# A change to a kernel

A Trainium2 kernel in raw Bass. Each change is traced through the code before it is run; then its result is given, and at the end why.

## The inputs

From the reference program:

~~~python
D_MODEL = 1024
BATCH = 1
SEQ = 256
DEPTH = 1
GRID_W = 64
CTX_LEN = 256
HEAD_DIM = 64
N_Q_HEADS = 8
N_KV_HEADS = 2
Q_PER_KV = N_Q_HEADS // N_KV_HEADS
ATTN_WIDTH = N_Q_HEADS * HEAD_DIM
KV_WIDTH = N_KV_HEADS * HEAD_DIM
WINDOW = 128
BLOCK = 128
ROPE_BASE = 10000.0
ROPE_PAIRS = HEAD_DIM // 4
CONV_WIDTH = D_MODEL // 2
CONV_K = 3
PEER_HEADS = 8
PEER_KEY_DIM = 256
PEER_N_KEYS = 128
PEER_N_EXPERTS = PEER_N_KEYS * PEER_N_KEYS
PEER_TOPK = 16
PEER_CHUNK = 128
N_MOD = 6
EPS = 1e-6
NEG_INF = -1e30
PROJ_SIZES = (ATTN_WIDTH, KV_WIDTH, KV_WIDTH, CONV_WIDTH, CONV_WIDTH, CONV_WIDTH, D_MODEL, D_MODEL)
PROJ_WIDTH = sum(PROJ_SIZES)
PROJ_SPLITS = tuple(int(s) for s in np.cumsum(PROJ_SIZES)[:-1])
KV_START = ATTN_WIDTH
KV_END = ATTN_WIDTH + 2 * KV_WIDTH
CHUNK = 64
N_META = 16
Q_BLOCK = 128
MLA_HEADS = 8
MLA_Q_RANK = 384
MLA_KV_RANK = 256
MLA_NOPE = 128
MLA_ROPE = 64
MLA_V = 128
ROPE_HALF = MLA_ROPE // 2
ROPE_THETA = 10000.0
GLA_HEADS = 4
GLA_DV = D_MODEL
def setup_inputs(seed=0):
    out = dict(first_inputs(seed))
    for name, value in second_inputs(seed + 1).items():
        if name != "x":
            out[name + "_2"] = value
    return out
def setup_inputs(seed=0):
    import zlib
    import numpy as np
    out = dict(_drawn_inputs(seed))
    spreads = {}
    factors = {'attn_sink': 5.771,
     'mla_q_norm_2': 8.0,
     'mla_kv_norm_2': 7.13,
     'qn_nope_2': 8.0,
     'qn_pe_2': 8.0,
     'kn_nope_2': 8.0,
     'kn_pe_2': 8.0,
     'gla_norm_2': 30.064,
     'gla_b_a_2': 3.889,
     'norm_ffn_2': 8.0}
    for name, (base, spread) in spreads.items():
        noise = np.random.default_rng([zlib.crc32(name.encode()), seed]).standard_normal(out[name].shape)
        drawn = base * np.exp(spread * noise) if base else spread * noise
        out[name] = jnp.asarray(drawn.astype(out[name].dtype))
    for name, factor in factors.items():
        out[name] = (out[name] * factor).astype(out[name].dtype)
    return out
~~~

## The kernel

This version passes the check below. Parts that the changes do not touch are left out, as marked.

~~~python
import math
import numpy as np
import concourse.bass as bass
from concourse import mybir
F32 = mybir.dt.float32
F32R = mybir.dt.float32r
U32 = mybir.dt.uint32
ALU = mybir.AluOpType
ACT = mybir.ActivationFunctionType
AX_X = mybir.AxisListType.X
P = 128
D = 1024
KD = D // P
T = 256
NT = T // P
CTX = 256
META = 16
TM = T + META
EPS = 1e-6
NEG = -1.0e30
HEAD = 64
GROUP = 4
WINDOW = 128
HEADS = 8
# ... lines 25 to 27 left out
LEVELS = 7
RING = 4
UNIT = KD * P
# ... lines 31 to 38 stand in the diff
MOD_ACC = 8
B_STAT = (3, 7)
B_SCORE = (4, 5)
B_PT = 6
# ... lines 43 to 63 left out
    at, n = {}, 0
# ... lines 65 to 80 left out
    ga, gv = w_in[:, 2304:3328], w_in[:, 3328:4352]
# ... lines 82 to 84 left out
    part = lambda i: w2[:, c[i]:c[i + 1]]
# ... lines 86 to 108 left out
    at, n = unit_table()
# ... lines 110 to 121 left out
    at, n = {}, 0
    for key, size in table:
        at[key] = (n, size)
# ... lines 125 to 142 left out
        first = i % (2 * half) < half
# ... lines 144 to 150 left out
        "iota": np.tile(np.arange(P), (P, 1)), "token": np.tile(i[:, None], (1, 64)),
# ... lines 152 to 154 left out
    place = np.where((i % HEAD < 32)[:, None], pos[None, :] // 64, pos[None, :] % 64).astype(f32)
# ... lines 156 to 160 left out
    first = {"rot": rotation(16), "cos": np.cos(angle), "sin": np.sin(angle),
             "mask": mask.transpose(1, 0, 2).reshape(P, -1)}
# ... lines 163 to 184 left out
        self.unit, self.ready, self.pairs, self.rows, self.cols = unit, ready, pairs, rows, cols
        self.engine, self.take = engine, take
        self.start, self.stop = True, True
        self.each = ()
def build(nc, stream, xc, metaT, vectors, common, consts1, consts2, keys1, keys2, w_a2, out):
    units, n_units = unit_table()
    top = [(nc.sbuf_base + 31) // 32 * 8]
    def place(name, shape, dtype=F32, at=None):
        size = math.prod(shape[1:])
        where = top[0] if at is None else at
        t = nc.alloc_sbuf_tensor_at(name, shape, dtype, offset=4 * where)
        if at is None:
            top[0] += (size + 7) // 8 * 8
        return t, where
    ring, _ = place("ring", [P, RING, UNIT])
    resid, _ = place("resid", [P, KD, T])
# ... lines 201 to 206 stand in the diff
    vec_at, n_vec = offsets(VECS)
    con_at, n_con = offsets(CONSTS)
    vec, _ = place("vec", [P, n_vec])
    con, _ = place("con", [P, n_con])
    mod, _ = place("mod", [P, 48, 2])
    scale1, _ = place("scale1", [P, KD, 2])
    scale2, _ = place("scale2", [P, KD])
    small, _ = place("small", [P, 32])
    half_gate, _ = place("half_gate", [P, KD])
# ... lines 216 to 223 stand in the diff
    def v_(name, i=0, n=1):
        a = vec_at[name][0] + i
        return vec[:, a:a + n]
# ... lines 227 to 229 left out
    ident, blk64, iota, ones = c_("ident"), c_("blk64"), c_("iota"), onesbuf[:, :]
# ... lines 231 to 233 left out
        def take(self, *shape):
            n = math.prod(shape)
            a = self.at
            self.at += n
            assert self.at <= self.n, (self.at, self.n)
            ap = self.t[:, a:a + n]
            if len(shape) == 2:
                ap = ap.rearrange("p (a b) -> p a b", a=shape[0])
            if len(shape) == 3:
                ap = ap.rearrange("p (a b c) -> p a b c", a=shape[0], b=shape[1])
            return ap
    gates_dram = {b: nc.dram_tensor(f"gates{b}", (P, P, P), F32, kind="Internal").ap() for b in (1, 2)}
    ps = nc.alloc_psum_tensor("ps", [P, 8, 512], F32)
    sems = {}
    def S(name):
        if name not in sems:
            sems[name] = nc.alloc_semaphore(name)
        return sems[name]
    def wait(eng, name, value):
        if value > 0:
            eng.wait_ge(S(name), value)
# ... lines 255 to 257 left out
    for unit in range(n_units):
# ... lines 259 to 263 left out
    def arrival(unit):
        return ring_full[place_of[unit]], 16 * nth_there[unit]
    def slot(unit):
        p = place_of[unit]
        return ring[:, p, :] if p < RING else s_area[:, (p - RING) * UNIT:(p - RING + 1) * UNIT]
# ... lines 269 to 286 left out
    G1.at = 3 * 2 * HALF
# ... lines 288 to 290 left out
    A2 = Space(arena, P * T)
# ... lines 292 to 297 left out
    hin, n2, sq2 = named("hin", KD, TM), A2.take(KD, TM), A2.take(KD, TM)
    cq_b, cqn, ckv_b, ckvn = named("cq", 3, T), A2.take(3, T), A2.take(2, TM), A2.take(2, TM)
    kpe_raw, kpe_n, kpe_rot = A2.take(TM), A2.take(TM), A2.take(TM)
    qnope, qnope_n = named("qnope", HEADS, T), named("qnope_n", HEADS, T)
    qpe, qpe_rot = named("qpe", 4, T), A2.take(4, T)
# ... lines 303 to 312 left out
    la, lb = G2.take(GLA_HEADS, TM), G2.take(GLA_HEADS, TM)
    silu_g = G2.take(KD, T)
    SA = Space(s_area, NT * HEADS * 2 * P)
# ... lines 316 to 321 stand in the diff
        out = []
        for shape in sizes:
# ... lines 324 to 345 left out
    acts = arena
    K = Space(gbuf, 10240)
# ... lines 348 to 351 left out
    gate_sum = K.take(2, 4)
    K.at = (K.at + 7) // 8 * 8
    picks_pos, _ = place("picks_pos", [P, 64], U32, at=gbuf_at + K.at)
# ... lines 355 to 370 stand in the diff
    def tile(group, unit, ready, pairs, rows, cols, engine, take):
        t = Tile(unit, ready, pairs, rows, cols, engine, take)
        if engine:
            taken[engine] += 1
        t.n, t.seq, t.bank = len(tiles), taken.get(engine, 0), len(tiles) % NPROJ
        tiles.append(t)
        group_of.setdefault(group, []).append(t.n)
    def std_pairs(unit, rhs, k=KD, at=0):
        return [(slot(unit)[:, at + i * P:at + (i + 1) * P], rhs[:, i]) for i in range(k)]
    def take_copy(dst):
        def f(kind, eng, src):
            return eng.copy(dst, src) if kind == "act" else eng.tensor_copy(dst, src)
        return f
    def take_func(dst, func):
        def f(kind, eng, src):
            return eng.activation(dst, src, func)
        return f
    def take_gate(dst):
        def f(kind, eng, src):
            return eng.activation(dst, src, ACT.Tanh, scale=0.5)
        return f
    def take_times(dst, other, scalar=None):
        def f(kind, eng, src):
            if scalar is None:
                return eng.tensor_tensor(dst, src, other, ALU.mult)
            return eng.scalar_tensor_tensor(dst, src, scalar, other, ALU.mult, ALU.mult)
        return f
    MOD_BANKS = (4, 5, 6, 7)
# ... lines 399 to 439 left out
    def v_pairs(u, src, t, n):
        return [(src[:, k, t:t + n], slot(u)[:, k * P:(k + 1) * P]) for k in range(KD)]
# ... lines 442 to 448 left out
        for _ in range((0, 2, 2, 1)[j]):
# ... lines 450 to 463 left out
        def f(kind, eng, src):
            chain(eng.tensor_tensor(z_b[:, i, :], src, gc_b[:, i, :], ALU.mult), eng)
            w = lambda tap: v_("conv_w", tap * 4 + i)
            chain(eng.tensor_scalar(conv_b[:, i, :], z_b[:, i, :], w(1), None, ALU.mult), eng)
            chain(eng.scalar_tensor_tensor(conv_b[:, i, 1:T], z_b[:, i, 0:T - 1], w(0), conv_b[:, i, 1:T],
                                           ALU.mult, ALU.add), eng)
            return eng.scalar_tensor_tensor(conv_b[:, i, 0:T - 1], z_b[:, i, 1:T], w(2), conv_b[:, i, 0:T - 1],
                                            ALU.mult, ALU.add)
# ... lines 472 to 496 left out
        def f(kind, eng, src):
            if n == 0:
                eng.wait_ge(S("taken_act"), sig1_taken)
            return eng.scalar_tensor_tensor(mixed[:, n, :], sga[:, n, :], 1.0, src, ALU.add, ALU.mult)
        return f
    def add_take(dst, gate, tmp):
        def f(kind, eng, src):
            chain(eng.scalar_tensor_tensor(tmp, gate, 1.0, src, ALU.add, ALU.mult), eng)
            return eng.tensor_tensor(dst, dst, tmp, ALU.add)
# ... lines 506 to 523 left out
        def f(kind, eng, src):
            dst = resid[:, n, :]
            if scalar is None:
                return eng.scalar_tensor_tensor(dst, src, 0.5, dst, ALU.mult, ALU.add)
            return eng.scalar_tensor_tensor(dst, src, scalar(n), dst, ALU.mult, ALU.add)
# ... lines 529 to 533 left out
    def group2(key, dst, ready, rhs, n, engine="act", k=KD, per=1, make=take_copy, width=None):
# ... lines 535 to 550 left out
    for i, u in enumerate(units["uq"]):
        for s in range(2):
            m = 2 * i + s
            dst = qnope[:, m, :] if m < HEADS else qpe[:, m - HEADS, :]
# ... lines 555 to 558 left out
    KT2 = [(0, P), (P, P), (T, META)]
    for half, u in enumerate(units["ukv_v"]):
        for t, (a, n) in enumerate(KT2):
# ... lines 562 to 571 stand in the diff
    gates2_taken = taken["act"]
    def wo_mla_take(n):
        def f(kind, eng, src):
            if n == 0:
                eng.wait_ge(S("taken_act"), gates2_taken)
            return eng.scalar_tensor_tensor(mixed2[:, n, :], sgate_a[:, n, :], 1.0, src, ALU.add, ALU.mult)
# ... lines 578 to 598 left out
    def pe_tiles(pe, numbers):
        for n in numbers:
            t = tiles[n]
            pe.wait_ge(S(arrival(t.unit)[0]), arrival(t.unit)[1])
            if t.ready:
                wait(pe, *t.ready)
            before = tiles[n - NPROJ] if n >= NPROJ else t
            if before.engine and n >= NPROJ:
                wait(pe, "taken_" + before.engine, before.seq)
            last = len(t.pairs) - 1
            for i, (lhs, rhs) in enumerate(t.pairs):
                for name in t.each:
                    wait(pe, name, i + 1)
                mm = pe.matmul(ps[0:t.rows, t.bank, 0:t.cols], lhs, rhs, start=(t.start and i == 0),
                               stop=(t.stop and i == last))
            mm.then_inc(S("tile_done"), 1)
    def take_tiles(kind, eng, numbers):
        for n in numbers:
            t = tiles[n]
            for m in weigh_at.get(n, ()):
                weigh_mod(kind, eng, m)
            if t.engine == kind:
                eng.wait_ge(S("tile_done"), n + 1)
                t.take(kind, eng, ps[0:t.rows, t.bank, 0:t.cols]).then_inc(S("taken_" + kind), 1)
# ... lines 623 to 632 stand in the diff
            self.each = each
            self.src = src
# ... lines 635 to 651 left out
        def act(self, eng):
            for r in self.ready:
                wait(eng, *r)
            for k in range(self.steps):
# ... lines 656 to 658 left out
                if self.each:
                    wait(eng, *self.each(k))
                eng.activation(self.squares[:, a, 0:self.cols], self.src[:, a, :], ACT.Square).then_inc(S("norm_squared"), 1)
            for g in range(len(self.groups)):
                eng.wait_ge(S("norm_inverted"), self.g0 + g + 1)
                r = self.root[:, (self.g0 + g) % 2, 0:self.cols]
# ... lines 665 to 670 stand in the diff
            for g, group in enumerate(self.groups):
                wait(eng, "norm_inverted", self.g0 + g - 1)
                bank = B_STAT[(self.g0 + g) % 2]
                for i, k in enumerate(group):
                    if self.each:
                        eng.wait_ge(S("norm_squared"), self.s0 + k + 1)
                    mm = eng.matmul(ps[:, bank, 0:self.cols], self.lhs, self.squares[:, k, 0:self.cols],
                                    start=(i == 0), stop=(i == len(group) - 1))
# ... lines 679 to 684 stand in the diff
                eng.wait_ge(S("norm_summed"), self.g0 + g + 1)
                chain(eng.tensor_scalar(r, ps[:, B_STAT[(self.g0 + g) % 2], 0:self.cols], 1.0 / self.width, EPS,
                                        ALU.mult, ALU.add), eng)
                eng.reciprocal(r, r).then_inc(S("norm_inverted"), 1)
            for r in self.ready:
                wait(eng, *r)
            n = len(self.groups)
            invert(0)
            for g in range(n):
# ... lines 694 to 700 left out
                for k in self.groups[g]:
                    ins = eng.scalar_tensor_tensor(self.dst(k), self.src[:, k, :], self.gain(k), root, ALU.mult, ALU.mult)
                    if self.done_each:
                        ins.then_inc(S(self.done_each), 1)
# ... lines 705 to 735 left out
    def early_hi(act, b, half, table="wq"):
        unit, h = units[f"{table}{b}"][0] + half // 2, halves(b, table) + half
# ... lines 738 to 742 left out
    def early_lo(dve, b, half, table="wq"):
        unit, h = units[f"{table}{b}"][0] + half // 2, halves(b, table) + half
# ... lines 745 to 748 left out
        def f(act, k):
            if k == KD - 2:
                early_hi(act, b, 0)
                early_hi(act, b, 1)
            if k == KD - 1:
                early_hi(act, b, 2)
# ... lines 755 to 757 left out
        def f(dve, root):
            for k in range(KD + ENTER_LAG):
                if k < KD:
                    dve.scalar_tensor_tensor(h_full[:, k, :], resid[:, k, :], gain(k), root, ALU.mult, ALU.mult)\
                       .then_inc(S("peer_in"), 1)
                j = k - ENTER_LAG
                if j < 0:
                    continue
                dve.wait_ge(S("hsplit_hi"), (b - 1) * KD + j + 1)
                hi, lo = hsplit[:, 0, j, :].bitcast(F32), hsplit[:, 1, j, :]
                if b == 1:
                    ins = dve.scalar_tensor_tensor(lo, h_full[:, j, :], mod[:, 24 + j, 0:1], hi, ALU.add, ALU.subtract)
                else:
                    ins = dve.tensor_tensor(lo, h_full[:, j, :], hi, ALU.subtract)
                ins.then_inc(S("hsplit_ready"), 1)
# ... lines 773 to 883 left out
    norm_ckv = Norm(ckv_b, sq2, 2, TM, [[0, 1]], ones, 256, rs2, [("norm_summed", 5)],
                    lambda k: v_("kv_norm", k), dst=lambda k: ckvn[:, k, :], done="ckv_ready")
    kpe3 = kpe_raw.rearrange("p (a t) -> p a t", a=1)
# ... lines 887 to 895 stand in the diff
                    [("o_gla_ready", 4), ("norm_summed", 27)], lambda k: v_("gla_norm", k % 2),
                    dst=lambda k: og_n[:, k, :], done="og_normed")
    ffn_taken = tiles[group_of["w_out"][-1]].seq
    norm_ffn = Norm(resid[:, :, :], sq2, KD, T, [list(range(KD))], ones, D, rs2, [],
                    None, apply=enter_peer(2, lambda k: v_("norm_ffn", k)), before_square=before_square(2),
                    each=lambda k: ("taken_dve", ffn_taken - KD + k + 1))
    rope_count = [0]
    class Rope:
        def __init__(self, items, n, rot, cos, sin, ready, tmp, done, taken=None):
# ... lines 905 to 957 left out
        def __init__(self, items, n_keys, key_tiles, scale, probs, pt, fill, ready, outs, step=None):
# ... lines 959 to 1085 left out
    for h in range(HEADS):
        outs2.append((region(h), attn2[:, h, :]))
        rows = slice((h % 2) * 64, (h % 2) * 64 + 64)
        for t in range(NT):
            q = slice(t * P, (t + 1) * P)
            items2.append(dict(
# ... lines 1092 to 1095 left out
                copy=h if t == NT - 1 else None, wait_out=h - 1))
    att2 = Attention(items2, TM, KT2, 192 ** -0.5, probs2, pt2,
                     pieces([group_of["gate_a"][4:], group_of["gate_b"]], len(items2)),
                     [("kn_ready", 1), ("rope2_ready", 2), ("taken_act", v2_taken)], outs2,
                     step=dict(pe=lambda eng, i: pe_gla_level(eng, i - 1), dve=lambda eng, i: dve_gla_level(eng, i),
                               act=lambda eng, i: act_gla_level(eng, i + 1)))
# ... lines 1102 to 1107 stand in the diff
                pe.wait_ge(S("gla_logit_taken"), 1)
            pe.matmul(ps[:, 4 + h % 3, 0:TM], wa2_b[0:16, h * P:(h + 1) * P], ga_b[0:16, :], start=True,
                      stop=True).then_inc(S("gla_logit"), 1)
    def dve_gla_decay(dve):
        dve.wait_ge(S("taken_act"), ga_taken)
# ... lines 1113 to 1135 left out
        act.activation(lb, lb, ACT.Exp, scale=-1.0).then_inc(S("gla_e"), 1)
        act.wait_ge(S("gla_e"), 1)
        act.activation(lb, lb, ACT.Ln, bias=1.0).then_inc(S("gla_log"), 1)
# ... lines 1139 to 1168 left out
        dist = t * LEVELS + n
# ... lines 1170 to 1183 left out
        src = ps[:, GLA_BANK, :].rearrange("p (h i) -> p h i", h=GLA_HEADS)
# ... lines 1185 to 1187 left out
        ins = dve.tensor_tensor(atmp, src, mask, ALU.mult)
# ... lines 1189 to 1191 left out
    def act_gla_level(act, m):
# ... lines 1193 to 1195 left out
        if n < LEVELS:
# ... lines 1197 to 1199 left out
            act.activation(gd, gd, ACT.Exp, scale=-1.0).then_inc(S("gla_fade"), 1)
    def pe_gla_level(pe, m):
# ... lines 1202 to 1204 left out
        wait(pe, "gla_kept", m)
# ... lines 1206 to 1208 left out
        mm.then_inc(S("gla_pair"), 1)
    def pe_gla_out(pe):
# ... lines 1211 to 1213 left out
        for h in range(GLA_HEADS):
            pe.transpose(ps[0:META, 3, h * P:(h + 1) * P], kdec[0][:, h, :], ident)
        for h in range(GLA_HEADS):
            mm = pe.transpose(ps[:, 6, h * P:(h + 1) * P], kdec[1][:, h, :], ident)
# ... lines 1218 to 1224 stand in the diff
            src = 2 if n == 0 else 0
            for h in range(GLA_HEADS):
                bank = 3 if h < 2 else 7
                mm = pe.matmul(ps[:, bank, (h % 2) * 256:(h % 2 + 1) * 256], kdecT[n][0:rows, h, :],
                               gv[0:rows, src, h * 256:(h + 1) * 256], start=True, stop=True)
            mm.then_inc(S("gla_state"), 1)
# ... lines 1231 to 1233 left out
        for t in range(NT):
            for h in range(GLA_HEADS):
                for e in range(2):
# ... lines 1237 to 1241 left out
                    if x % 4 == 3:
                        mm.then_inc(S("gla_o"), 1)
# ... lines 1244 to 1257 left out
    def act_gla_out(act):
        act.wait_ge(S("gla_turned"), 1)
        act.copy(kdecT[0][0:META, :, :], ps[0:META, 3, :].rearrange("p (h d) -> p h d", h=GLA_HEADS))
        act.copy(kdecT[1], ps[:, 6, :].rearrange("p (h d) -> p h d", h=GLA_HEADS)).then_inc(S("gla_turned_copied"), 1)
# ... lines 1262 to 1273 left out
        return pe.matmul(ps[:, bank, 0:T], w_lo, m_both[:, 0, :], start=False, stop=stop)
    UB = 4
# ... lines 1276 to 1282 stand in the diff
    TAKE_SLOT = 2 * TURN_UNIT + 4
    NQ = 16
    BEFORE = {"wq": 0, "u": NQ, "v": NQ + P}
    PER_BLOCK = NQ + 2 * P
    def halves(b, table):
        return ((b - 1) * PER_BLOCK + BEFORE[table]) * 2
    def banks_freed(b, table):
        return (b - 1) * (NQ + P + 4) + BEFORE[table]
    def peer_pe_scores(pe, b):
        pe.wait_ge(S("u_bank_free"), banks_freed(b, "u") + 4)
        pe.wait_ge(S(f"keys_loaded{b}"), 16)
        for t in range(NT):
            for j in range(16):
                bank = (4 if t == 0 else 0) + j // 4
                mm = pe.matmul(ps[:, bank, (j % 4) * P:(j % 4 + 1) * P],
                               q_area[:, j * T + t * P:j * T + (t + 1) * P], keys_area[:, j, :], start=True, stop=True)
                if j % 4 == 3:
                    mm.then_inc(S("peer_scored"), 1)
    def peer_act_scores(act, b):
        for m in range(8):
            t, n = m // 4, m % 4
# ... lines 1304 to 1310 stand in the diff
            eng.wait_ge(S("u_bank_free"), i * per + (banks_freed(b, table) + s + 1))
        if kind == "act":
            eng.wait_ge(S(arrival(unit)[0]), i * (16 * per // RING) + arrival(unit)[1])
        for half in range(2):
            hslot = (h0 + half) % HLRING
            raw = slot(unit)[:, half * HALF:(half + 1) * HALF]
            if kind == "pe":
                eng.wait_ge(S("split_hi"), i * 2 * per + (h0 + half + 1))
                eng.wait_ge(S("split_lo"), i * 2 * per + (h0 + half + 1))
                for n in range(KD // 2):
# ... lines 1321 to 1325 left out
                    mm = passes(eng, ps[:, s % 4, 0:T], w, m, k == 0, k == KD - 1)
                mm.then_inc(S("split_used"), 1)
            if kind == "act" and 2 * s + half >= ready:
                eng.wait_ge(S("split_used"), i * 2 * per + (h0 + half + HLRING * b - HLRING + 1))
                eng.copy(hl[:, hslot, 0, :], raw).then_inc(S("split_hi"), 1)
            if kind == "dve" and 2 * s + half >= ready:
                eng.wait_ge(S("split_hi"), i * 2 * per + (h0 + half + 1))
                eng.tensor_tensor(hl[:, hslot, 1, :], raw, hl[:, hslot, 0, :].bitcast(F32), ALU.subtract)\
# ... lines 1334 to 1340 stand in the diff
            for s in range(UB):
                u_unit(kind, eng, b, i, s, table=table)
    def load_gelu(act, b):
        act.activation(small[:, 15 + b:16 + b], v_("sink"), ACT.Gelu)
    def take_unit(eng, b, i, s, per=4, table="u"):
        eng.wait_ge(S("split_used"), i * 2 * per + (halves(b, table) + HLRING * b + 2 * s + 2))
        dst, func = (acts, ACT.Gelu) if table == "u" else (q_area, ACT.Copy)
        eng.activation(dst[:, ds(i * (per * T) + s * T, T)], ps[:, s % 4, 0:T], func).then_inc(S("u_bank_free"), 1)
    def topk_part(eng, i, q, n):
        t, h = i // 2, (i % 2) * ITEMS + q
        scores = s_area[:, t * 2048 + h * 256:t * 2048 + (h + 1) * 256]
        at = slice(q * TOPK, q * TOPK + 8)
# ... lines 1353 to 1375 left out
        if n == 6:
            eng.max(best[:, at], keybuf[:, :])
        if n == 7:
            eng.max_index(picks_pos[:, at], best[:, at], keybuf[:, :])
# ... lines 1380 to 1386 stand in the diff
    def lookup_part(eng, b, i, n):
        best = picks_best[:, i, :].rearrange("p (m k) -> p m k", k=TOPK)
        g4 = gates[:, i, :].rearrange("p (m k) -> p m k", k=TOPK)
        row = slice(i % 2 * 64, i % 2 * 64 + 64)
# ... lines 1391 to 1395 left out
        if n == 1:
            eng.tensor_scalar(rank1, pos_f, 1.0 / TOPK, -15.0 / 32, ALU.mult, ALU.add)
            eng.drain()
# ... lines 1399 to 1440 left out
        late = gates[:, 2:4, :].rearrange("p a b -> p (a b)")
# ... lines 1442 to 1444 left out
    def pool_scatter(pool, b):
# ... lines 1446 to 1448 left out
        for i in range(2):
            pool.wait_ge(S("picks_ready"), 2 * (b - 1) + i + 1)
            for head in range(ITEMS):
                wait(pool, "scattered", 16 * sent)
# ... lines 1453 to 1461 left out
    PER_ZERO = P * P // ZEROS // ZERO_PARTS
    def zero_part(eng, b, n):
# ... lines 1464 to 1520 stand in the diff
        at = s % GATE_RING
        dve.wait_ge(S(f"gates_in{at}"), i * 16 + 16 * ((b - 1) * N_IT + s // GATE_RING + 1))
        c = ds(i * (UB * T) + s * T, P)
        dve.tensor_tensor(acts[:, c], acts[:, c], gring[:, at, :], ALU.mult).then_inc(S("gate_applied"), 1)
    def v_loop(kind, eng, b):
        v_first = units[f"v{b}"][0]
        def last_banks(pe):
            for half in range(2):
                for s in (UB - 2, UB - 1):
                    h = halves(b, "v") + 2 * s + half
                    pe.wait_ge(S("split_hi"), (N_IT - 1) * 2 * UB + h + 1)
                    pe.wait_ge(S("split_lo"), (N_IT - 1) * 2 * UB + h + 1)
                for n in range(KD // 2):
                    for s in (UB - 2, UB - 1):
                        hslot = (halves(b, "v") + 2 * s + half) % HLRING
                        w = [hl[:, hslot, x, n * P:(n + 1) * P] for x in range(2)]
                        mm = wide_passes(pe, half * KD // 2 + n, w[0], w[1], csplit[:, s % CRING, :, :], False, s == UB - 1)
# ... lines 1538 to 1547 stand in the diff
                c = ds(i * (UB * T) + s * T, T)
                if kind == "act":
                    eng.wait_ge(S(arrival(unit)[0]), i * 16 + arrival(unit)[1])
                for half in range(2):
                    hslot = (h0 + half) % HLRING
                    part = slice(half * HALF, (half + 1) * HALF)
                    if kind == "act":
                        eng.wait_ge(S("split_used"), i * 2 * UB + (h0 + half + HLRING * b - HLRING + 1))
# ... lines 1556 to 1571 stand in the diff
                            w = [hl[:, hslot, x, n * P:(n + 1) * P] for x in range(2)]
                            mm = wide_passes(eng, half * KD // 2 + n, w[0], w[1], csplit[:, cslot, :, :],
                                             first and s == 0, False)
# ... lines 1575 to 1584 stand in the diff
        if kind == "pe":
            last_banks(eng)
    def peer_pe(pe, b):
        u_unit("pe", pe, b, 0, 0, first=True, table="wq")
        pe.wait_ge(S("peer_in"), KD * b)
        pe.drain().then_inc(S("split_used"), HLRING - EARLY)
# ... lines 1591 to 1597 left out
        u_loop("pe", pe, b, 1, TURN_UNIT // UB)
        for s in range(TURN_UNIT // UB * UB, P):
# ... lines 1600 to 1613 stand in the diff
        enter_act(act, b)
        for s in range(UB):
# ... lines 1616 to 1621 left out
        take_unit(act, b, NQ // UB, -1, table="wq")
        early_hi(act, b, 3, "u")
# ... lines 1624 to 1641 stand in the diff
            u_unit("dve", dve, b, 0, s, table="wq", ready=EARLY)
        u_loop("dve", dve, b, 1, NQ // UB, table="wq")
        for half in range(HLRING):
            early_lo(dve, b, half, "u")
        dve.wait_ge(S("peer_s_copied"), 8 * b)
        def between(n):
            i, step = divmod(n, ROUND_SLOTS)
            if i < ROUNDS and step < ITEMS * ITEM_SLOTS:
                topk_part(dve, i, *divmod(step, ITEM_SLOTS))
            elif i < ROUNDS:
# ... lines 1652 to 1666 stand in the diff
            src = ps[:, k, part * T:(part + 1) * T]
            if b == 1:
# ... lines 1669 to 1671 left out
        for k in range(KD + 1):
            half, n = divmod(k, KD // 2)
            if k < KD:
                if n < KD // 2 - 1:
                    dve.wait_ge(S("bank_final"), (b - 1) * (KD - 2) + half * (KD // 2 - 1) + n + 1)
                else:
                    dve.wait_ge(S("split_used"), used - 2 + 2 * half)
# ... lines 1679 to 1925 left out
~~~

## The check

Each version is built for the chip and then run in the instruction-level simulator with its race detector on. The run must end, and the outputs must be finite and agree with the reference within bounds. A version can fail by a data race, a semaphore race, a deadlock, NaN or inf, wrong values, a read of memory that it has not written, or a refusal by the build. The simulator fills memory that was never written with NaN and refuses most reads of bytes that still belong to an earlier tile.

## Change 1, to the kernel above

~~~diff
--- before.py
+++ after.py
@@ -31,8 +31,11 @@
 HALF = UNIT // 2
 HLRING = 4
 CRING = 4
-GRING = 4
-ACT_HOT = 4
+HOT_RING = 3
+PER_GROUP = 4
+N_GROUPS = P // PER_GROUP
+LATE = 12
+FIRST_LATE = P - LATE
 GATE_RING = 4
 ZEROS = 512
 NPROJ = 3
@@ -201,6 +204,9 @@
     s_area, _ = place("s_area", [P, NT * HEADS * 2 * P])
     arena, _ = place("arena", [P, P * T])
     gbuf, gbuf_at = place("gbuf", [P, 10240])
+    keybuf, _ = place("keybuf", [P, 2 * P])
+    tmpbuf, _ = place("tmpbuf", [P, 2 * P])
+    place("late_rest", [P, 4 * P])
     hl, _ = place("hl", [P, HLRING, 2, HALF], F32R, at=gbuf_at)
     hsplit, _ = place("hsplit", [P, 2, KD, T], F32R, at=gbuf_at + 2 * HLRING * HALF)
     csplit, _ = place("csplit", [P, CRING, 2, T], F32R, at=gbuf_at + 2 * HLRING * HALF + 2 * KD * T)
@@ -216,8 +222,6 @@
     twice_w, _ = place("twice_w", [P, 2, KD])
     onesbuf, _ = place("onesbuf", [P, P])
     topbuf, _ = place("topbuf", [P, 2, TOPK])
-    keybuf, _ = place("keybuf", [P, 2 * P])
-    tmpbuf, _ = place("tmpbuf", [P, 2 * P])
     gring, _ = place("gring", [P, GATE_RING, P])
     zeros, _ = place("zeros", [P, ZEROS])
     assert top[0] * 4 <= nc.sbuf_usable_end, (top[0] * 4, nc.sbuf_usable_end)
@@ -316,6 +320,7 @@
     sgate_a, sgate_b = SA.take(KD, T), SA.take(KD, T)
     gq, gk = A2.take(GLA_HEADS, T), A2.take(GLA_HEADS, TM)
     gv = A2.take(3, D)
+    gv_rows = A2.take(2, TM)
     assert hin.shape[1] * TM >= 4 * GLA_HEADS * P and P == T // 2
     def over(first, *sizes):
         at = arena_at(first)
@@ -355,16 +360,14 @@
     picks_key, _ = place("picks_key", [P, 2, 64], U32, at=gbuf_at + K.at + 64)
     picks_at, _ = place("picks_at", [P, 2, 64], U32, at=gbuf_at + K.at + 192)
     K.take(320)
+    late, _ = place("late", [P, LATE, P], at=gbuf_at + K.at)
+    assert K.at + LATE * P <= 10240 + 8 * P
     hit = s_area[:, 0:64 * TOPK].rearrange("p (c a) -> p c a", a=TOPK)
     KINDS = 5
-    sel = s_area[:, 1024:1024 + KINDS * P].rearrange("p (c t) -> p c t", c=KINDS)
-    hot1 = gbuf[:, 0:GRING * 8 * P].rearrange("p (r t i) -> p r t i", r=GRING, t=8)
-    hot2 = gbuf[:, GRING * 8 * P:2 * GRING * 8 * P].rearrange("p (r t i) -> p r t i", r=GRING, t=8)
     H = Space(s_area, NT * HEADS * 2 * P)
-    H.take(1664)
-    first_rows = [H.take(P) for _ in range(3)]
-    hot_dist = [H.take(ACT_HOT, P) for _ in range(2)]
-    first_rows += [H.take(P) for _ in range(5)]
+    hot1 = H.take(HOT_RING, PER_GROUP, P)
+    hot2 = H.take(HOT_RING, PER_GROUP, P)
+    sel = H.take(KINDS, P)
     tiles = []
     taken = {"act": 0, "dve": 0}
     group_of = {}
@@ -562,10 +565,16 @@
             pairs = [(ckvn[:, k, a:a + n], slot(u)[:, k * 512:(k + 1) * 512]) for k in range(2)]
             tile("ukv_v", u, None, pairs, n, 512, "act", take_copy(v2[0:n, t, half * 512:(half + 1) * 512]))
     v2_taken = taken["act"]
+    def gv_take(i):
+        def f(kind, eng, src):
+            wait(eng, "gv_turned", i - 1)
+            return eng.copy(gv_rows[:, i % 2, :], src)
+        return f
+    gv_tile, gv_seq = [], []
     for i, u in enumerate(units["gv"]):
-        for t, (a, n) in enumerate(KT2):
-            tile("gv", u, None, v_pairs(u, n2, a, n), n, P, "act", take_copy(gv[0:n, t, i * P:(i + 1) * P]))
-    gv_taken = taken["act"]
+        tile("gv", u, None, std_pairs(u, n2), P, TM, "act", gv_take(i))
+        gv_tile.append(len(tiles) - 1)
+        gv_seq.append(taken["act"])
     group2("gg", silu_g, None, nT, T, make=lambda d: take_func(d, ACT.Silu))
     group2("gate_a", sgate_a, None, nT, T, make=take_gate)
     group2("gate_b", sgate_b, None, nT, T, make=take_gate)
@@ -623,10 +632,40 @@
     def pieces(group, parts):
         n = group_of[group] if isinstance(group, str) else [m for g in group for m in g]
         return [n[len(n) * i // parts:len(n) * (i + 1) // parts] for i in range(parts)]
+    GV_GROUPS = ((0,), (1,), (), (2,), (3,), (), (4,), (5,), (), (6,), (7,), ())
+    GV_HALF = 4
+    def pe_gv_turn(pe, i):
+        pe.wait_ge(S("taken_act"), gv_seq[i])
+        if i == GV_HALF:
+            pe.wait_ge(S("gv_kept"), 1)
+        for t, (a, n) in enumerate(KT2):
+            mm = pe.transpose(ps[0:n, 4 + t, i % GV_HALF * P:(i % GV_HALF + 1) * P], gv_rows[:, i % 2, a:a + n], ident)
+        mm.then_inc(S("gv_turned"), 1)
+    def act_gv_keep(act, half):
+        act.wait_ge(S("gv_turned"), GV_HALF * (half + 1))
+        for t, (a, n) in enumerate(KT2):
+            ins = act.copy(gv[0:n, t, half * 512:(half + 1) * 512], ps[0:n, 4 + t, :])
+        ins.then_inc(S("gv_kept"), 1)
+    def gv_fill(kind, eng, g):
+        for i in GV_GROUPS[g]:
+            if kind == "pe":
+                pe_tiles(eng, gv_tile[i:i + 1])
+                if i:
+                    pe_gv_turn(eng, i - 1)
+            else:
+                take_tiles("act", eng, gv_tile[i:i + 1])
+                if i == GV_HALF:
+                    act_gv_keep(eng, 0)
+        if g == len(GV_GROUPS) - 1:
+            if kind == "pe":
+                pe_gv_turn(eng, len(gv_tile) - 1)
+            else:
+                act_gv_keep(eng, 1)
     norm_count = [0, 0, 0]
     class Norm:
         def __init__(self, src, squares, n, cols, groups, lhs, width, root, ready, gain, dst=None, done=None, apply=None, fill=None,
-                     each=None, done_each=None, before_square=None):
+                     each=None, done_each=None, before_square=None, beside=None):
+            self.beside = beside
             self.before_square = before_square
             self.fill = fill
             self.done_each = done_each
@@ -665,6 +704,8 @@
                 eng.sqrt(r, r).then_inc(S("norm_rooted"), 1)
                 if self.fill:
                     take_tiles("act", eng, self.fill[g])
+                if self.beside:
+                    self.beside("act", eng, g)
         def pe(self, eng):
             if not self.each:
                 eng.wait_ge(S("norm_squared"), self.s0 + 1)
@@ -679,6 +720,8 @@
                 mm.then_inc(S("norm_summed"), 1)
                 if self.fill:
                     pe_tiles(eng, self.fill[g])
+                if self.beside:
+                    self.beside("pe", eng, g)
         def dve(self, eng):
             def invert(g):
                 r = self.root[:, (self.g0 + g) % 2, 0:self.cols]
@@ -887,9 +930,9 @@
     norm_kpe = Norm(kpe3, sq2, 1, TM, [[0]], blk64, 64, rs2, [("norm_summed", 6)],
                     lambda k: v_("kn_pe"), dst=lambda k: kpe_n, done="kpe_ready")
     norm_qn = Norm(qnope, sq2, HEADS, T, flat_groups(HEADS), ones, P, rs2, [("taken_act", uq_taken), ("norm_summed", 7)],
-                   lambda k: v_("qn_nope"), dst=lambda k: qnope_n[:, k, :], done="qn_ready", fill=pieces("gv", 12)[:HEADS])
+                   lambda k: v_("qn_nope"), dst=lambda k: qnope_n[:, k, :], done="qn_ready", beside=gv_fill)
     norm_qpe = Norm(qpe, sq2, 4, T, flat_groups(4), blk64, 64, rs2, [("norm_summed", 15)],
-                    lambda k: v_("qn_pe"), dst=lambda k: qpe[:, k, :], done="qpe_ready", fill=pieces("gv", 12)[HEADS:])
+                    lambda k: v_("qn_pe"), dst=lambda k: qpe[:, k, :], done="qpe_ready", beside=lambda kind, eng, g: gv_fill(kind, eng, HEADS + g))
     norm_kn = Norm(knope, sq2, HEADS, TM, flat_groups(HEADS), ones, P, rs2, [("taken_act", uk_taken), ("norm_summed", 19)],
                    lambda k: v_("kn_nope"), dst=lambda k: knope_n[:, k, :], done="kn_ready", fill=pieces([group_of["gg"][4:], group_of["gate_a"][:4]], HEADS))
     norm_gla = Norm(o_gla, sq2, KD, T, [[2 * h, 2 * h + 1] for h in range(GLA_HEADS)], ones, 256, rs2,
@@ -1102,6 +1145,7 @@
     GLA_BANK = 3
     def pe_gla_decay(pe):
         pe.wait_ge(S("taken_act"), ga_taken)
+        pe.wait_ge(S("gv_kept"), 2)
         pe.wait_ge(S("wa2_loaded"), 16)
         for h in range(GLA_HEADS):
             if h == 3:
@@ -1218,7 +1262,7 @@
         mm.then_inc(S("gla_turned"), 1)
         pe_tiles(pe, group_of["wo_mla"][1:2])
         pe.wait_ge(S("gla_turned_copied"), 1)
-        pe.wait_ge(S("taken_act"), gv_taken)
+        pe.wait_ge(S("gv_kept"), 2)
         pe.wait_ge(S("norm_inverted"), 27)
         for n in range(2):
             rows = META if n == 0 else P
@@ -1276,7 +1320,7 @@
     N_IT = P // UB
     ITEMS = 4
     ROUNDS = NT * HEADS // ITEMS
-    ITEM_SLOTS, LOOK_SLOTS = 10, 18
+    ITEM_SLOTS, LOOK_SLOTS = 9, 18
     ROUND_SLOTS = ITEMS * ITEM_SLOTS + LOOK_SLOTS
     EXP_LAG = 2
     TURN_UNIT = ROUNDS * ROUND_SLOTS // 2 + 1
@@ -1304,7 +1348,7 @@
             act.wait_ge(S("peer_scored"), (b - 1) * 8 + m + 1)
             act.copy(s_area[:, t * 2048 + n * 512:t * 2048 + (n + 1) * 512],
                      ps[:, (4 if t == 0 else 0) + n, :]).then_inc(S("peer_s_copied"), 1)
-    def u_unit(kind, eng, b, i, s, per=4, extra=None, first=False, table="u", ready=0):
+    def u_unit(kind, eng, b, i, s, per=4, extra=None, first=False, table="u", ready=0, take=True):
         unit = units[f"{table}{b}"][0] + s
         h0 = halves(b, table) + 2 * s
         if kind == "pe":
@@ -1334,7 +1378,7 @@
                    .then_inc(S("split_lo"), 1)
             if kind == "dve" and extra:
                 extra(2 * s + half)
-        if kind == "act" and not (first and s < 2):
+        if kind == "act" and take and not (first and s < 2):
             take_unit(eng, b, i, s - 2, per, table)
     def u_loop(kind, eng, b, it0, it1, table="u"):
         with eng.Fori(it0, it1) as i:
@@ -1380,7 +1424,7 @@
             eng.match_replace(tmpbuf[:, :], best[:, at], keybuf[:, :], NEG)
         if n == 8:
             eng.max(best[:, at8], tmpbuf[:, :])
-        if n == 9:
+            eng.drain()
             eng.max_index(picks_pos[:, at8], best[:, at8], tmpbuf[:, :])
         eng.drain()
     ROUND = 1.5 * 2.0 ** 23
@@ -1464,57 +1508,70 @@
         rows = gates_dram[b].rearrange("j i t -> j (i t)")[:, n * PER_ZERO * ZEROS:(n + 1) * PER_ZERO * ZEROS]
         wide = zeros[:, :].rearrange("p (o n) -> p o n", o=1).broadcast_to([P, PER_ZERO, ZEROS])
         eng.dma_start(rows.rearrange("j (o n) -> j o n", o=PER_ZERO), wide).then_inc(S(f"zeroed{b}"), 16)
-    NG = P // 8
-    HOT_AHEAD = 2
+    FIRST_STEP = FIRST_LATE - 1
+    STEPS = LATE
+    def groups_of(step):
+        return [g for g in range(N_GROUPS) if g * STEPS // N_GROUPS == step]
+    def on_act(g):
+        return 1 + g % 2
     def base(b):
-        return (b - 1) * (NG + GRING)
-    def dve_hots(dve, b, g, slot_):
-        if g < 2:
-            dve.wait_ge(S("split_used"), halves(b, "u") + HLRING * b + 2 * P - 3 + g)
-        else:
-            dve.wait_ge(S("e_ready"), base(b) + g + 1)
-        c = slice(g * 8, g * 8 + 8)
-        dve.tensor_tensor(hot1[:, slot_, :, :], sel[:, 0, c].rearrange("p (t o) -> p t o", o=1).broadcast_to([P, 8, P]),
-                          iota.rearrange("p (o i) -> p o i", o=1).broadcast_to([P, 8, P]), ALU.is_equal)
-        if g == 1:
-            dve.wait_ge(S("e_ready"), base(b) + g + 1)
-        for t in range(ACT_HOT, 8):
-            ins = dve.tensor_scalar(hot2_row(g, t), iota, sel[:, 1, g * 8 + t:g * 8 + t + 1],
-                                    sel[:, 2, g * 8 + t:g * 8 + t + 1], ALU.is_equal, ALU.mult)
+        return (b - 1) * N_GROUPS
+    def hot_slot_free(eng, b, g):
+        if g >= HOT_RING:
+            eng.wait_ge(S("e_ready"), base(b) + g - HOT_RING + 1)
+    def dve_hots(dve, b, g):
+        hot_slot_free(dve, b, g)
+        at = g * PER_GROUP
+        c = slice(at, at + PER_GROUP)
+        dve.tensor_tensor(hot1[:, g % HOT_RING, :, :],
+                          sel[:, 0, c].rearrange("p (t o) -> p t o", o=1).broadcast_to([P, PER_GROUP, P]),
+                          iota.rearrange("p (o i) -> p o i", o=1).broadcast_to([P, PER_GROUP, P]), ALU.is_equal)
+        for t in range(on_act(g), PER_GROUP):
+            ins = dve.tensor_scalar(hot2[:, g % HOT_RING, t, :], iota, sel[:, 1, at + t:at + t + 1],
+                                    sel[:, 2, at + t:at + t + 1], ALU.is_equal, ALU.mult)
         ins.then_inc(S("hots_dve"), 1)
-    def hot2_row(g, t):
-        return first_rows[t] if g == 0 else hot2[:, g % GRING, t, :]
-    def act_hots(act, b, g, slot_):
+    def act_hots(act, b, g):
         if g == 0:
             act.wait_ge(S("sel_taken"), b)
-        dist = hot_dist[slot_ % 2]
-        one = lambda c, t: sel[:, c, g * 8 + t:g * 8 + t + 1]
-        for t in range(ACT_HOT):
-            ins = act.activation(dist[:, t, :], iota, ACT.Abs, bias=one(3, t))
+        hot_slot_free(act, b, g)
+        one = lambda c, t: sel[:, c, g * PER_GROUP + t:g * PER_GROUP + t + 1]
+        row = lambda t: hot2[:, g % HOT_RING, t, :]
+        for t in range(on_act(g)):
+            ins = act.activation(row(t), iota, ACT.Abs, bias=one(3, t))
         ins.then_inc(S("hot_dist_ready"), 1)
-        act.wait_ge(S("hot_dist_ready"), g + ((b - 1) * NG + 1))
-        if g > 0:
-            act.wait_ge(S("e_ready"), base(b) + g + 1)
-        for t in range(ACT_HOT):
-            ins = act.activation(hot2_row(g, t), dist[:, t, :], ACT.Relu, bias=one(2, t), scale=one(4, t))
+        act.wait_ge(S("hot_dist_ready"), base(b) + g + 1)
+        for t in range(on_act(g)):
+            ins = act.activation(row(t), row(t), ACT.Relu, bias=one(2, t), scale=one(4, t))
         ins.then_inc(S("hots_act"), 1)
-    def e_banks(slot_):
-        return ps[:, 2 * slot_:2 * slot_ + 2, :].rearrange("p s n -> p (s n)")
-    def pe_gates(pe, b, g, slot_):
-        pe.wait_ge(S("hots_dve"), g + ((b - 1) * NG + 1))
-        pe.wait_ge(S("hots_act"), g + ((b - 1) * NG + 1))
-        pe.wait_ge(S("gated"), g + (base(b) + 1))
-        for t in range(8):
-            mm = pe.matmul(e_banks(slot_)[:, t * P:(t + 1) * P], hot1[:, slot_, t, :], hot2_row(g, t),
+    def e_bank(g):
+        return ps[:, 4 + g % 4, :].rearrange("p (t i) -> p i t", t=PER_GROUP)
+    def pe_gates(pe, b, g):
+        pe.wait_ge(S("hots_dve"), base(b) + g + 1)
+        pe.wait_ge(S("hots_act"), base(b) + g + 1)
+        if g >= 4:
+            pe.wait_ge(S("late_kept"), base(b) + g - 3)
+        for t in range(PER_GROUP):
+            mm = pe.matmul(ps[:, 4 + g % 4, t * P:(t + 1) * P], hot1[:, g % HOT_RING, t, :], hot2[:, g % HOT_RING, t, :],
                            start=True, stop=True)
         mm.then_inc(S("e_ready"), 1)
-    def dve_multiply(dve, b, g, slot_):
+    def acts_of(g):
+        return acts[:, :].rearrange("p (i t) -> p i t", t=T)[:, :, P + g * PER_GROUP:P + (g + 1) * PER_GROUP]
+    def dve_multiply(dve, b, g):
         if g == 0:
-            dve.wait_ge(S("u_bank_free"), banks_freed(b + 1, "wq"))
-        dve.wait_ge(S("e_ready"), g + (base(b) + GRING + 1))
-        a8 = acts[:, :].rearrange("p (i t) -> p i t", t=T)[:, :, ds(g * 8 + P, 8)]
-        src = e_banks(slot_).rearrange("p (t i) -> p i t", t=8)
-        dve.tensor_tensor(a8, a8, src, ALU.mult).then_inc(S("gated"), 1)
+            dve.wait_ge(S("u_bank_free"), banks_freed(b, "u") + FIRST_LATE + 4)
+        dve.wait_ge(S("e_ready"), base(b) + g + 1)
+        a4 = acts_of(g)[:, 0:FIRST_LATE, :]
+        dve.tensor_tensor(a4, a4, e_bank(g)[:, 0:FIRST_LATE, :], ALU.mult).then_inc(S("gated"), 1)
+    def act_keep_late(act, b, g):
+        act.wait_ge(S("gated"), base(b) + g + 1)
+        if g == 0 and b > 1:
+            act.wait_ge(S("late_used"), b - 1)
+        act.copy(late[:, :, g * PER_GROUP:(g + 1) * PER_GROUP], e_bank(g)[:, FIRST_LATE:P, :]).then_inc(S("late_kept"), 1)
+    def dve_multiply_late(dve, b):
+        dve.wait_ge(S("late_kept"), base(b + 1))
+        dve.wait_ge(S("u_bank_free"), banks_freed(b + 1, "wq"))
+        a = acts[:, FIRST_LATE * T:].rearrange("p (i t) -> p i t", t=T)[:, :, P:T]
+        dve.tensor_tensor(a, a, late[:, :, :], ALU.mult).then_inc(S("late_used"), 1)
     def ds(a, n):
         return bass.ds(a, n) if not isinstance(a, int) else slice(a, a + n)
     def multiply(dve, b, i, s):
@@ -1538,10 +1595,24 @@
                     if n < KD // 2 - 1:
                         mm.then_inc(S("bank_final"), 1)
                 mm.then_inc(S("split_used"), 2)
+        def first_weights():
+            for half in range(2):
+                h = halves(b, "v") + half
+                part = slice(half * HALF, (half + 1) * HALF)
+                if kind == "act":
+                    if half == 0:
+                        eng.wait_ge(S(arrival(v_first)[0]), arrival(v_first)[1])
+                    eng.wait_ge(S("split_used"), h + HLRING * b - HLRING + 1)
+                    eng.copy(hl[:, h % HLRING, 0, :], slot(v_first)[:, part]).then_inc(S("split_hi"), 1)
+                if kind == "dve":
+                    eng.wait_ge(S("split_hi"), h + 1)
+                    eng.tensor_tensor(hl[:, h % HLRING, 1, :], slot(v_first)[:, part], hl[:, h % HLRING, 0, :].bitcast(F32),
+                                      ALU.subtract).then_inc(S("split_lo"), 1)
         def body(i, first, last):
             for s in range(UB):
                 if kind == "pe" and last and s >= UB - 2:
                     continue
+                split_ahead = first and s == 0
                 unit = v_first + s
                 cslot = s % CRING
                 h0 = halves(b, "v") + 2 * s
@@ -1556,16 +1627,22 @@
                         if half == 0:
                             eng.wait_ge(S("gate_applied"), i * UB + ((b - 1) * P + s + 1))
                             eng.copy(csplit[:, cslot, 0, :], acts[:, c]).then_inc(S("csplit_hi"), 1)
-                        eng.copy(hl[:, hslot, 0, :], slot(unit)[:, part]).then_inc(S("split_hi"), 1)
+                        if not split_ahead:
+                            eng.copy(hl[:, hslot, 0, :], slot(unit)[:, part]).then_inc(S("split_hi"), 1)
                     if kind == "dve":
                         if half == 0:
                             eng.wait_ge(S("csplit_hi"), i * UB + ((b - 1) * P + s + 1))
-                            eng.tensor_tensor(csplit[:, cslot, 1, :], acts[:, c], csplit[:, cslot, 0, :].bitcast(F32),
-                                              ALU.subtract)
-                        eng.wait_ge(S("split_hi"), i * 2 * UB + (h0 + half + 1))
-                        eng.tensor_tensor(hl[:, hslot, 1, :], slot(unit)[:, part], hl[:, hslot, 0, :].bitcast(F32),
-                                          ALU.subtract).then_inc(S("split_lo"), 1)
+                            ins = eng.tensor_tensor(csplit[:, cslot, 1, :], acts[:, c],
+                                                    csplit[:, cslot, 0, :].bitcast(F32), ALU.subtract)
+                            if split_ahead:
+                                ins.then_inc(S("csplit_first"), 1)
+                        if not split_ahead:
+                            eng.wait_ge(S("split_hi"), i * 2 * UB + (h0 + half + 1))
+                            eng.tensor_tensor(hl[:, hslot, 1, :], slot(unit)[:, part], hl[:, hslot, 0, :].bitcast(F32),
+                                              ALU.subtract).then_inc(S("split_lo"), 1)
                     if kind == "pe":
+                        if split_ahead and half == 0:
+                            eng.wait_ge(S("csplit_first"), b)
                         eng.wait_ge(S("split_hi"), i * 2 * UB + (h0 + half + 1))
                         eng.wait_ge(S("split_lo"), i * 2 * UB + (h0 + half + 1))
                         for n in range(KD // 2):
@@ -1575,10 +1652,19 @@
                         mm.then_inc(S("split_used"), 1)
                 if kind == "dve" and not (last and s >= UB - 2):
                     multiply(eng, b, i, s + 2)
+        first_weights()
+        if kind == "act":
+            take_unit(eng, b, N_IT, -1)
+            for g in groups_of(STEPS - 1):
+                act_keep_late(eng, b, g)
         if kind == "dve":
+            for g in groups_of(STEPS - 1):
+                dve_multiply(eng, b, g)
             for s in range(2):
                 multiply(eng, b, 0, s)
         body(0, True, False)
+        if kind == "dve":
+            dve_multiply_late(eng, b)
         with eng.Fori(1, N_IT - 1) as i:
             body(i, False, False)
         body(N_IT - 1, False, True)
@@ -1600,14 +1686,11 @@
             u_unit("pe", pe, b, 0, s)
             if s == TURN_UNIT:
                 pe_turn(pe, b)
-        pe.drain().then_inc(S("e_ready"), GRING)
-        pe.drain().then_inc(S("gated"), GRING)
-        pe.wait_ge(S("u_bank_free"), banks_freed(b, "u") + P + 2)
-        pe_gates(pe, b, 0, 0)
+            if s >= FIRST_STEP:
+                for g in groups_of(s - FIRST_STEP):
+                    pe_gates(pe, b, g)
         pe.wait_ge(S("u_bank_free"), banks_freed(b + 1, "wq"))
-        for g in range(1, NG):
-            pe_gates(pe, b, g, g % GRING)
-        pe.wait_ge(S("gated"), b * (NG + GRING))
+        pe.wait_ge(S("late_kept"), base(b + 1))
         v_loop("pe", pe, b)
     def peer_act(act, b):
         act.drain().then_inc(S("u_bank_free"), 4)
@@ -1624,18 +1707,29 @@
         peer_act_scores(act, b)
         load_gelu(act, b)
         exp_at = {(i * ROUND_SLOTS + ITEMS * ITEM_SLOTS) // 2 + EXP_LAG: i for i in range(ROUNDS)}
-        for s in range(P):
+        for s in range(FIRST_STEP):
             u_unit("act", act, b, 0, s, first=True, ready=HLRING)
             if s in exp_at:
                 i = exp_at[s]
                 act.wait_ge(S("gates_shifted"), ROUNDS * (b - 1) + i + 1)
                 act.activation(gates[:, i, :], gates[:, i, :], ACT.Exp).then_inc(S("gates_exp"), 1)
-        act_hots(act, b, 0, 0)
-        take_unit(act, b, N_IT, -2)
-        take_unit(act, b, N_IT, -1)
-        for g in range(1, NG):
-            act_hots(act, b, g, g % GRING)
-        act.wait_ge(S("gated"), b * (NG + GRING))
+        first = groups_of(0)
+        act_hots(act, b, first[0])
+        u_unit("act", act, b, 0, FIRST_STEP)
+        for g in first[1:]:
+            act_hots(act, b, g)
+        take_unit(act, b, 0, FIRST_STEP - 1)
+        for step in range(STEPS):
+            s = FIRST_STEP + step
+            u_unit("act", act, b, 0, s + 1, take=False)
+            if step:
+                now = groups_of(step)
+                act_hots(act, b, now[0])
+                for g in groups_of(step - 1):
+                    act_keep_late(act, b, g)
+                for g in now[1:]:
+                    act_hots(act, b, g)
+            take_unit(act, b, 0, s)
         v_loop("act", act, b)
     def peer_dve(dve, b):
         for s in range(UB):
@@ -1652,15 +1746,20 @@
                 lookup_part(dve, b, i, step - ITEMS * ITEM_SLOTS)
             if n == TAKE_SLOT:
                 take_turned(dve, b)
-        for s in range(P):
+        for s in range(FIRST_STEP):
             u_unit("dve", dve, b, 0, s, extra=between, ready=HLRING)
-        for g in range(HOT_AHEAD):
-            dve_hots(dve, b, g, g)
-        for g in range(NG):
-            if g + HOT_AHEAD < NG:
-                dve_hots(dve, b, g + HOT_AHEAD, (g + HOT_AHEAD) % GRING)
-            dve_multiply(dve, b, g, g % GRING)
-        dve.wait_ge(S("gated"), b * (NG + GRING))
+        first = groups_of(0)
+        for g in first[:-1]:
+            dve_hots(dve, b, g)
+        u_unit("dve", dve, b, 0, FIRST_STEP)
+        dve_hots(dve, b, first[-1])
+        for step in range(STEPS):
+            if step:
+                for g in groups_of(step - 1):
+                    dve_multiply(dve, b, g)
+                for g in groups_of(step):
+                    dve_hots(dve, b, g)
+            u_unit("dve", dve, b, 0, FIRST_STEP + step + 1)
         v_loop("dve", dve, b)
         used = halves(b + 1, "wq") + HLRING * b
         def add_half(k, part):
~~~

### Trace

1. Hunks in diff order.
 - Constants: `HOT_RING` 3, `PER_GROUP` 4, `N_GROUPS` 32, `LATE` 12, `FIRST_LATE` 116.
 - `keybuf`, `tmpbuf` and a new `late_rest` are placed right after `gbuf`.
 - `gv_rows` is added in A2.
 - `late` is placed at `gbuf_at + K.at`. `hot1` and `hot2` move into `s_area`, where `sel` already was.
 - The gv projection makes transposed tiles. PE turns them through banks 4 to 6, with `gv_turned` and `gv_kept`.
 - Norms gain `beside`; the `gv_taken` wait becomes `gv_kept` 2.
 - `ITEM_SLOTS` goes from 10 to 9, with a drain between `max` and `max_index`.
 - Gate building goes into groups of four in banks 4 to 7, beside the last u units. ACT stores rows 116 to 127 in `late`.
 - `v_loop` splits its first weights early and runs `dve_multiply_late` after `body(0)`. The peer drivers are rewritten.

2. gv turning. `gv_take(i)` waits `gv_turned` >= i-1 before writing row buffer i%2. Tile 2 needs turn 0, count 1. Tile 7 needs turn 5, count 6. PE runs turn(i-1) after tile i, so tile 2 is preceded by turns 0 and 1 only as far as turn 0, issued after tile 1. Could tile 4 lock? ACT takes tile 4, then waits `gv_turned` >= 4. PE issues turn 3 after tile 4 and needs only tile 3 taken. Turn 4 comes after tile 5 and waits `gv_kept` 1, which ACT has given. Group 11 ends with turn 7 and keep 1. No cycle.

3. gv shapes. KT2 gives n = 128, 128, 16. Each transpose writes 128 columns of fp32 at (i%4)*128, filling 512 columns per bank, and the copies read exactly `0:n` of those. PE waits `gv_kept` 2 before the decay matmuls reuse banks 4 to 6. Closed for the consumer side; what left those banks earlier is in omitted lines.

4. Slots for top-k. ROUND_SLOTS = 4*9+18 = 54, and four rounds make 216. TURN_UNIT = 109 and TAKE_SLOT = 222. DVE gives slots 0 to 229 over 115 units, so slot 222 runs. The last Exp is at unit (162+36)/2+2 = 101, below 115. The drain orders `max` before `max_index`.

5. Group schedule. `groups_of(0)` is 0, 1, 2; `groups_of(10)` is 27, 28, 29; `groups_of(11)` is 30, 31. PE at s = 115 builds 0 to 2, at s = 126 builds 30 and 31, and at s = 127 none. Slot reuse: g = 3 waits `e_ready` 1; g = 30 waits `e_ready` 28, given at s = 125. Bank reuse: g = 29 waits `late_kept` 26, that is g = 25 kept. ACT keeps it in step 10 after `act_hots` 27, whose slot needs only g = 24. DVE multiplies g = 25 at the start of step 10. No cycle appears. For b = 2 every count shifts by `base` = 32, which equals the number of increments per block.

6. Which columns of `acts`? `dve_multiply` covers rows 0 to 115 and waits for `banks_freed(b, "u")` + FIRST_LATE + 4, that is 120 above the base, four from the opening drain plus 116 takes of the u units. Unit 115 is taken at the end of ACT's step 0, before DVE's multiply in step 1 is needed. Rows 116 and up are written by later takes and are disjoint. Bank access: DVE reads, then ACT reads after `gated`, then PE writes after `late_kept`; ordered.

7. `s_area` use: hot1 1536 + hot2 1536 + sel 640 = 3712 words of 4096. The scores and `hit` are finished before slot 222. Closed as far as the printed lines go.

8. `late` in words. UNIT = 1024 and HALF = 512. `hl` takes 4*2*512 = 4096 words, gbuf offsets 0 to 4095. `hsplit` takes 2*8*256 = 4096, offsets 4096 to 8191. `csplit` starts at 4096 + 4096 = 8192 and takes 4*2*256 = 2048, so it ends exactly at 10240. Slot 3 of `csplit` is 9728 to 10239.
 `late` is 12*128 = 1536 words from K.at. The new assert is K.at + 1536 <= 10240 + 1024, so K.at <= 9728. The extra 1024 words are keybuf 256 + tmpbuf 256 + late_rest 512, contiguous after `gbuf`. Whatever the omitted lines make K.at, a build that passes the assert starts `late` at or below 9728, and `late` covers all of slot 3 (for K.at at least 8704).

9. Question: is `late` consumed before slot 3 is written? `late` is filled before `v_loop`'s first body, the final groups by `act_keep_late(eng, b, g)` with g = 30, 31. Its only reader is `dve_multiply_late(eng, b)`, placed after `body(0, True, False)`.
 In `body(0)`, s = 0, 1, 2, 3 give cslot = `s % CRING` = 0, 1, 2, 3. At s = 3 ACT waits `gate_applied` for unit 3, which DVE gives at s = 1. ACT then runs `eng.copy(csplit[:, cslot, 0, :], acts[:, c])` into 9728 to 9983. DVE waits `csplit_hi` for it and writes `csplit[:, 3, 1, :]` into 9984 to 10239. Both precede the late multiply in DVE's order.

10. Effect, taking K.at = 9728, the most favourable value. Late rows 0 and 1 now hold the high part of coefficient row 3, and rows 2 and 3 hold its low part. `dve_multiply_late` multiplies `acts` rows 116 to 119, tokens 128 to 255, by these instead of the gates. A smaller K.at damages more rows.
 Is it a race? ACT's overwrite follows ACT's own keep copy, with a `late_kept`/`split_used` chain through PE between. DVE's read follows `csplit_hi`. At K.at = 9728 ACT's run-ahead into slots 0 and 1 is outside `late`. The accesses are ordered and the bytes are finite and written. The result is wrong data, in both blocks b = 1 and b = 2.

11. Remaining: `first_weights` issues half 0 and 1 under `split_used` waits. ACT's h + 4b - 3 and DVE's `split_hi` match the removed in-loop copies, and `split_ahead` skips them once. PE's `csplit_first` >= b replaces the low-part ordering formerly carried by `split_lo`. Closed.

12. Forecast: no lock or unordered access is found in the traced parts. The ordered overwrite of `late` by `csplit` slot 3 is met on every schedule. It replaces the gates of at least four expert rows for half the tokens, so the output should be finite and outside the bounds. A smaller K.at could also expose a race with ACT's next writes, which the printed lines do not settle.

Verdict before the run: it gives wrong values (chance of passing: 14 in 100).

### Result

The version failed with a data race.

~~~text
RaceCondition: Single-core race (core 0)
READ(late_75) without proper synchronization with prior op WRITE(csplit_59) which is DVE instruction #1068, but this READ is only synchronized with DVE instructions through #1067.
Prior Instruction I-7391 : DVE TensorTensor wait:S[csplit_hi]>=3 out=[dt.float32r@csplit_59_set+1280:[[2048, 128], [1, 256]]] in=[dt.float32@arena_52_set+512:[[32768, 128], [1, 256]], dt.float32@csplit_59_set+1024:[[2048, 128], [1, 256]]] op=AluOpType.subtract 
Current Instruction I-7408 : DVE TensorTensor wait:S[u_bank_free]>=148 out=[dt.float32@arena_52_set+29824:[[32768, 128], [256, 12], [1, 128]]] in=[dt.float32@arena_52_set+29824:[[32768, 128], [256, 12], [1, 128]], dt.float32@late_75_set:[[1536, 128], [1, 1536]]] op=AluOpType.mult  update:S[late_used]++1
~~~

## Trying a fix

Step 9 found the overlap at slot 3; `csplit` slot 2 too overlaps `late`, since `csplit_59` +1280 is 2*512 + 256, its low part (I-7391, #1068). I-7408 knows DVE only through #1067. `late` must be read before the first `gate_applied`, because `multiply` releases ACT's slots 0 and 1 before `body(0)`.

~~~diff
--- before.py
+++ after.py
@@ -1661,9 +1661,8 @@
             for g in groups_of(STEPS - 1):
                 dve_multiply(eng, b, g)
+            dve_multiply_late(eng, b)
             for s in range(2):
                 multiply(eng, b, 0, s)
         body(0, True, False)
-        if kind == "dve":
-            dve_multiply_late(eng, b)
         with eng.Fori(1, N_IT - 1) as i:
             body(i, False, False)
~~~

Every `csplit` write of the block now follows the read of `late`: ACT's through `gate_applied`, DVE's through its wait on `csplit_hi`, which ACT gives only after that. The earlier waits need ACT's last take and keeps of groups 30 and 31, which need only `split_used` and the `gated` increments DVE has already issued, so no cycle appears. No count or space changes. The remaining risk is a fault in later code or left-out lines that this race hid, such as another user of the bytes under `late`. Chance of passing: 80 in 100.

The patched version passed the check.

The run confirms that reading `late` before `multiply` clears the check (not run on a chip). The patch cures the fault: in each block `csplit` overwrites gates already used. "must be read before the first `gate_applied`" guesses at K.at, which is set in left-out lines; the overlap with slot 2's low part shows only that it is below 9728. From 9216 up, reading just before `body(0)` suffices. "need only `split_used`" omits ACT's wait on `arrival(v_first)`. The late multiply no longer overlaps the first v units.

## Why change 1 failed

The deciding rule is the message's: a DVE read needs proof that an earlier DVE write is complete. The Trainium skill's VectorE page agrees that program order does not make a same-engine read-after-write safe. Before the change there was no `late` under `csplit`: the built gate rows were multiplied straight out of PSUM. A chip would be harmed: even in perfect order, gates are replaced by `csplit` data before the multiply.

The trace in hindsight. Steps 8 and 9 found the real overlap. Step 10 then went wrong: from "DVE's read follows `csplit_hi`", which is true, it concluded "The accesses are ordered", which is false. It took DVE program order plus ACT's semaphore as proof that DVE's own `csplit[:, cslot, 1, :]` write had completed. The printed code shows otherwise. Only the `split_ahead` write increments `csplit_first`. The later low writes carry no increment, and in the printed lines DVE does not wait on `split_lo`, which follows them. The two waits in `dve_multiply_late` concern ACT's copies and the bank takes. Even at K.at = 9728, slot 3's low part would be written and read this way, so the race needed no smaller K.at.

Step 12 repeats the error in "no lock or unordered access is found in the traced parts": the slot 3 low write and the late read were in the traced parts and are unordered. Its hedge pointed at "ACT's next writes"; the reported pair is DVE against DVE. Its ranking put wrong values first, although the detector stops at the unproved read before any output is compared.

To carry over. When a new buffer is laid over a ring through a second name, compare word ranges and lifetimes. Then check, for each write into the overlap that comes before the read, that a wait or an explicit drain proves the write complete to the reader, even on the same Vector queue, directly or through other engines, before ruling out a race.
